# A change to a kernel

A Trainium2 kernel in Tile. Each change is traced through the code before it is run; then its result is given, and at the end why.

## The inputs

From the reference program:

~~~python
D_MODEL = 2048
BATCH = 1
SEQ = 256
DEPTH = 2
N_MIXERS = 2
BLOCK = 128
NEG_INF = -1e30
RMS_EPS = 1e-6
FOX_HEAD_DIM = 64
FOX_HEADS = D_MODEL // FOX_HEAD_DIM
FOX_WIDTH = FOX_HEADS * FOX_HEAD_DIM
FOX_IN = 4 * FOX_WIDTH + FOX_HEADS
SWA_HEAD_DIM = 64
SWA_Q_HEADS = D_MODEL // SWA_HEAD_DIM
SWA_KV_HEADS = SWA_Q_HEADS // 8
SWA_GROUP = SWA_Q_HEADS // SWA_KV_HEADS
SWA_WINDOW = 128
SWA_WIDTH = SWA_Q_HEADS * SWA_HEAD_DIM
SWA_KV_WIDTH = SWA_KV_HEADS * SWA_HEAD_DIM
SWA_IN = 2 * SWA_WIDTH + 2 * SWA_KV_WIDTH
ROPE_THETA = 500000.0
ROT_DIM = SWA_HEAD_DIM // 4
N_FOX_LAYERS = (DEPTH + 1) // 2
N_SWA_LAYERS = DEPTH // 2
kernel_name = "fox_swa_sink_interleaved_gated_hybrid"
_drawn_inputs = setup_inputs
def setup_inputs(seed: int = 0) -> dict:
    key = jax.random.key(seed)
    ks = jax.random.split(key, 10)
    x = jax.random.normal(ks[0], (BATCH, SEQ, D_MODEL), jnp.float32)
    norm_g = 1.0 + 0.02 * jax.random.normal(ks[1], (DEPTH, D_MODEL), jnp.float32)
    fox_w_in = jax.random.normal(ks[2], (N_FOX_LAYERS, D_MODEL, FOX_IN), jnp.float32) * D_MODEL ** -0.5
    fox_b_f = (jnp.linspace(1.0, 6.0, FOX_HEADS, dtype=jnp.float32)[None, :]
               + 0.1 * jax.random.normal(ks[3], (N_FOX_LAYERS, FOX_HEADS), jnp.float32))
    fox_w_out = jax.random.normal(ks[4], (N_FOX_LAYERS, FOX_WIDTH, D_MODEL), jnp.float32) * FOX_WIDTH ** -0.5
    swa_w_in = jax.random.normal(ks[5], (N_SWA_LAYERS, D_MODEL, SWA_IN), jnp.float32) * D_MODEL ** -0.5
    swa_sinks = 0.5 * jax.random.normal(ks[6], (N_SWA_LAYERS, SWA_Q_HEADS), jnp.float32)
    swa_w_out = jax.random.normal(ks[7], (N_SWA_LAYERS, SWA_WIDTH, D_MODEL), jnp.float32) * SWA_WIDTH ** -0.5
    final_g = 1.0 + 0.02 * jax.random.normal(ks[8], (D_MODEL,), jnp.float32)
    return {"x": x, "norm_g": norm_g, "fox_w_in": fox_w_in, "fox_b_f": fox_b_f,
            "fox_w_out": fox_w_out, "swa_w_in": swa_w_in, "swa_sinks": swa_sinks,
            "swa_w_out": swa_w_out, "final_g": final_g}
def setup_inputs(seed=0):
    import zlib
    import numpy as np
    out = dict(_drawn_inputs(seed))
    spreads = {}
    factors = {'norm_g': 6.62, 'swa_sinks': 60.662, 'final_g': 8.166}
    for name, (base, spread) in spreads.items():
        noise = np.random.default_rng([zlib.crc32(name.encode()), seed]).standard_normal(out[name].shape)
        drawn = base * np.exp(spread * noise) if base else spread * noise
        out[name] = __import__('jax').numpy.asarray(drawn.astype(out[name].dtype))
    for name, factor in factors.items():
        out[name] = (out[name] * factor).astype(out[name].dtype)
    return out
~~~

## The kernel

This version passes the check below.

~~~python
from contextlib import ExitStack
import numpy as np
import concourse.bass as bass
import concourse.tile as tile
from concourse import mybir
from concourse.masks import make_identity
from concourse._compat import with_exitstack
F32 = mybir.dt.float32
F32R = mybir.dt.float32r
AF = mybir.ActivationFunctionType
ALU = mybir.AluOpType
AX = mybir.AxisListType
P = 128
S = 256
D = 2048
KT = D // P
H = 32
HD = 64
KVH = 4
ROT = 16
EPS = 1e-6
HP = 200
WARM = 9
V_PARTS = (1, 1, 2, 3, 3, 3, 3)
QK_PARTS = (1, 1, 2, 4, 4, 4)
NORM0 = 82
ROWS0 = 10
FORGET = 6
FORGOT = 20
BIAS = 14
SCALE_DUE = 8
FOX_DUE = ((16, 34, 80), (32, 58, 106))
FOX_FIRST = ((46, 66, 90), (62, 82, 106))
FOX_LAST = ((14, 32, 80), (34, 72, 86))
SWA_DUE = ((16, 40, 52), (44, 64, 74))
SWA_LAST = ((26, 45, 56), (30, 56, 68))
WBUFS = 5
LOOK = WBUFS - 2
NEG = -1e30
LOWEST = -3.4e38
SCALE = HD ** -0.5
@with_exitstack
def trunk(
    ctx: ExitStack,
    tc: tile.TileContext,
    xt_d: bass.AP,
    xtok_d: bass.AP,
    g_d: bass.AP,
    bf_d: bass.AP,
    vf_d: bass.AP,
    fox_in_d: bass.AP,
    fox_out_d: bass.AP,
    swa_in_d: bass.AP,
    swa_out_d: bass.AP,
    sink_d: bass.AP,
    rope_d: bass.AP,
    tail_g_d: bass.AP,
    out_d: bass.AP,
    tail_d: bass.AP,
):
    nc = tc.nc
    def mm(*args, **kw):
        tc.keep_in_program_order(nc.tensor.matmul(*args, **kw))
    def transpose(out, in_, ident):
        tc.keep_in_program_order(nc.tensor.transpose(out, in_, ident))
    cpool = ctx.enter_context(tc.tile_pool(name="const", bufs=1))
    g_sb = cpool.tile([P, 3, KT], F32, name="g_sb")
    nc.scalar.dma_start(out=g_sb, in_=g_d)
    big = ctx.enter_context(tc.tile_pool(name="big", bufs=1))
    wpool = ctx.enter_context(tc.tile_pool(name="weights", bufs=WBUFS))
    work = ctx.enter_context(tc.tile_pool(name="work", bufs=2))
    dram = ctx.enter_context(tc.tile_pool(name="dram", bufs=1, space=bass.MemoryType.DRAM))
    ps_acc = ctx.enter_context(tc.tile_pool(name="ps_acc", bufs=4, space=bass.MemoryType.PSUM))
    ps_s = ctx.enter_context(tc.tile_pool(name="ps_s", bufs=2, space=bass.MemoryType.PSUM))
    ps_t = ctx.enter_context(tc.tile_pool(name="ps_t", bufs=1, space=bass.MemoryType.PSUM))
    ps_y = ctx.enter_context(tc.tile_pool(name="ps_y", bufs=1, space=bass.MemoryType.PSUM))
    xs = big.tile([P, KT, 2, S], F32R, name="xs")
    ys = big.tile([P, KT, 2, S], F32R, name="ys")
    xT = big.tile([P, KT, S], F32, name="xT")
    nc.scalar.dma_start(out=xT[:, 1:2, :], in_=xt_d[:, 1:2, :])
    nc.scalar.preload_act_table_set("natural_log_exp_and_others")
    clock = [0]
    due = {}
    def after(steps, fn):
        due.setdefault(clock[0] + max(steps, 1), []).append(fn)
    def tick():
        clock[0] += 1
        for fn in due.pop(clock[0], ()):
            with tc.high_priority(HP):
                fn()
    bf_sb = cpool.tile([H, 1], F32, name="bf_sb")
    nc.gpsimd.dma_start(out=bf_sb, in_=bf_d)
    ones = cpool.tile([P, P], F32, name="ones")
    nc.vector.memset(ones, 1.0)
    warm = ps_s.tile([P, 512], F32, tag="S", name="warm")
    for _ in range(WARM):
        mm(warm[:, 0:P], ones, ones, start=True, stop=True)
    def fill_where_not(ap, pattern, base, mult):
        nc.gpsimd.affine_select(
            out=ap, in_=ap, compare_op=ALU.is_ge, fill=NEG, base=base,
            pattern=pattern, channel_multiplier=mult,
        )
    def inv_rms(sums, name, columns):
        ps = ps_s.tile([P, 512], F32, tag="S", name=f"ps_{name}")
        for i, a in enumerate(sums):
            mm(ps[:, 0:S], ones, a, start=i == 0, stop=i == len(sums) - 1)
        n = S
        if columns:
            n = S + 2
            for th in range(2):
                for i, a in enumerate(sums):
                    mm(
                        ps[:, S + th : S + th + 1], a[:, th * P : (th + 1) * P], ones[:, 0:1],
                        start=i == 0, stop=i == len(sums) - 1,
                    )
        v = cpool.tile([P, S + 2], F32, tag="rms_v", name=f"v_{name}")[:, 0:n]
        nc.vector.tensor_scalar(v, ps[:, 0:n], 1.0 / D, EPS, op0=ALU.mult, op1=ALU.add)
        r = cpool.tile([P, S + 2], F32, tag="rms_r", name=f"r_{name}", bufs=2)[:, 0:n]
        nc.scalar.activation(r, v, AF.Ln)
        nc.scalar.activation(r, r, AF.Exp, scale=-0.5)
        t = cpool.tile([P, S + 2], F32, tag="rms_t", name=f"t_{name}")[:, 0:n]
        nc.vector.scalar_tensor_tensor(out=t, in0=r, scalar=-0.5, in1=r, op0=ALU.mult, op1=ALU.mult)
        nc.vector.tensor_mul(t, t, v)
        nc.vector.scalar_tensor_tensor(out=r, in0=t, scalar=1.5, in1=r, op0=ALU.add, op1=ALU.mult)
        return r
    def split_x(kt, layer):
        g = g_sb[:, layer, kt : kt + 1]
        nc.scalar.activation(xs[:, kt, 0, :], xT[:, kt, :], AF.Copy, scale=g)
        nc.vector.scalar_tensor_tensor(
            out=xs[:, kt, 1, :], in0=xT[:, kt, :], scalar=g, in1=xs[:, kt, 0, :].bitcast(F32),
            op0=ALU.mult, op1=ALU.subtract,
        )
    class Unit:
        def __init__(self, pieces, kind, consume, n=256, acts=None, halves=True, early=False, acc=None):
            self.kind, self.consume, self.n, self.halves = kind, consume, n, halves
            self.early, self.acc = early, acc or (ps_acc, "acc")
            self.acts = xs if acts is None else acts
            self.parts, kt = [], 0
            for src, sizes in pieces:
                off = 0
                for s in sizes:
                    self.parts.append((src, off, sum(sizes), kt, s))
                    off += s
                    kt += s
            assert kt == KT
            self.ps = [None, None]
    loaded = {}
    STAGES = (("row", S, 4), ("pts", 3 * P, 4), ("gt", 2 * S, 3), ("st", 6 * P, 2))
    state = {"after_norm": []}
    def load(unit, p):
        src, off, total, kt0, s = unit.parts[p]
        n = unit.n
        if off == 0:
            for tag, size, bufs in STAGES:
                if unit.early and total * n <= size:
                    raw = work.tile([P, size], F32, tag=tag, name="wraw", bufs=bufs)
                    break
            else:
                raw = wpool.tile([P, 2048], F32, tag="wraw", name="wraw", bufs=3)
            raw = raw[:, 0 : total * n].rearrange("p (k n) -> p k n", n=n)
            nc.sync.dma_start(out=raw, in_=src)
            unit.raw = raw
        raw = unit.raw[:, off : off + s, :]
        w = wpool.tile([P, 2048], F32R, tag="w", name="w")
        w = w[:, 0 : 2 * s * n].rearrange("p (k h n) -> p k h n", h=2, n=n)
        state["split"] = nc.scalar.copy(w[:, :, 0, :], raw)
        nc.vector.tensor_tensor(
            out=w[:, :, 1, :], in0=raw, in1=w[:, :, 0, :].bitcast(F32), op=ALU.subtract
        )
        loaded[unit, p] = w
    def block(unit, p, c):
        _, _, _, kt0, s = unit.parts[p]
        w, a = loaded[unit, p], unit.acts
        if p == 0:
            pool, tag = unit.acc
            unit.ps[c] = pool.tile([P, 512], F32, tag=tag, name="acc")
        n = unit.n if unit.kind == "tok" else S
        both, ps = unit.ps[c], unit.ps[c][:, 0:n]
        cs = slice(c * P, (c + 1) * P)
        def operands(i):
            kt = kt0 + i
            if unit.kind == "tok":
                return a[:, kt, 0, cs], a[:, kt, 1, cs], w[:, i]
            return w[:, i, 0, cs], w[:, i, 1, cs], a[:, kt]
        first, last = kt0 == 0, kt0 + s == KT
        ops = [operands(i) for i in range(s)]
        if unit.halves:
            for i, (sh, _, mv) in enumerate(ops):
                mm(both, sh, mv.rearrange("p h n -> p (h n)"), start=first and i == 0, stop=False)
                if i % 2:
                    tick()
            if s % 2:
                tick()
            for i, (_, sl, mv) in enumerate(ops):
                mm(ps, sl, mv[:, 0, :], start=False, stop=last and i == s - 1)
                if i % 2:
                    tick()
        else:
            for i, (sh, sl, mv) in enumerate(ops):
                mm(ps, sh, mv[:, 0, :], start=first and i == 0, stop=False)
                mm(ps, sh, mv[:, 1, :], start=False, stop=False)
                mm(ps, sl, mv[:, 0, :], start=False, stop=last and i == s - 1)
                tick()
        if p == len(unit.parts) - 1:
            unit.consume(c, unit.ps[c])
    def low_half(ps):
        s = work.tile([P, S], F32, tag="row", name="half", bufs=4)
        nc.scalar.copy(s, ps[:, S : 2 * S])
        return s
    def whole(src, kind, consume, **kw):
        return Unit([(src[q], [4, 4]) for q in range(2)], kind, consume, **kw)
    def silu(z):
        e = work.tile([P, 2, S], F32, tag="gate_e", name="gate_e", bufs=1)[:, 0 : z.shape[1], :]
        nc.scalar.activation(e, z, AF.Abs)
        nc.scalar.activation(e, e, AF.Exp, scale=-1.0)
        nc.scalar.activation(e, e, AF.Ln, bias=1.0)
        nc.vector.scalar_tensor_tensor(
            out=e, in0=z, scalar=0.0, in1=e, op0=ALU.min, op1=ALU.subtract
        )
        nc.scalar.activation(e, e, AF.Exp)
        nc.vector.tensor_mul(z, z, e)
    def gate_consumer(get_r, group, singly=False):
        def consume(c, ps):
            if c == 0:
                group.gt = work.tile([P, 2, S], F32, tag="gt", name="gt", bufs=3)
                group.gates = [None, None]
            g = group.gt[:, c, :]
            nc.vector.tensor_add(g, ps[:, 0:S], low_half(ps))
            nc.vector.tensor_mul(g, g, get_r()[:, 0:S])
            if singly:
                silu(group.gt[:, c : c + 1, :])
                group.gates[c] = g
            elif c == 1:
                silu(group.gt)
                group.gates = [group.gt[:, j, :] for j in range(2)]
        return consume
    BLK = ((slice(0, P), 0), (slice(P, 3 * P), 1))
    def biased(pss, bias, scale):
        st = work.tile([P, 2, 3 * P], F32, tag="st", name="st")
        mx = work.tile([P, 2, 2], F32, tag="mx", name="mx")
        for hh in range(2):
            for rng, qb in BLK:
                nc.vector.tensor_tensor_reduce(
                    out=st[:, hh, rng], in0=pss[hh][:, rng], in1=bias(hh, rng), scale=scale,
                    scalar=LOWEST, op0=ALU.add, op1=ALU.max, accum_out=mx[:, qb, hh : hh + 1],
                )
        return st, mx
    def exps(st, nm):
        l = work.tile([P, 2, 2], F32, tag="l", name="l")
        for hh in range(2):
            for rng, qb in BLK:
                nc.scalar.activation(
                    st[:, hh, rng], st[:, hh, rng], AF.Exp,
                    bias=nm[:, qb, hh : hh + 1], accum_out=l[:, qb, hh : hh + 1],
                )
        return l
    def normalise(st, l):
        rl = work.tile([P, 2, 2], F32, tag="rl", name="rl")
        nc.vector.reciprocal(rl, l)
        for hh in range(2):
            for rng, qb in BLK:
                nc.vector.tensor_scalar_mul(st[:, hh, rng], st[:, hh, rng], rl[:, qb, hh : hh + 1])
    TOP, BOTTOM = slice(0, HD), slice(HD, P)
    def stack_q(t):
        q2 = work.tile([P, 2, S], F32R, tag="q2", name="q2")
        for hh, (w, other) in enumerate(((TOP, BOTTOM), (BOTTOM, TOP))):
            nc.scalar.copy(q2[w, hh, :], t[w, :])
            nc.vector.tensor_sub(q2[other, hh, :], t[w, :], q2[w, hh, :].bitcast(F32))
        return q2
    def score(pss, q2, kk):
        for rng, qb in BLK:
            keys = rng.stop - rng.start
            for hh in range(2):
                q = q2[:, hh, qb * P : (qb + 1) * P]
                for part in range(2):
                    mm(
                        pss[hh][:, rng], q, kk[hh][:, part, 0:keys],
                        start=part == 0, stop=part == 1,
                    )
    class Pair:
        def __init__(self, kt, scores, v_of, gate, prepare=None):
            self.kt, self.scores, self.v_of, self.gate = kt, scores, v_of, gate
            self.prepare = prepare
            self.pts = [None, None]
        def early(self):
            self.bias = self.prepare()
        def s(self):
            self.st = self.scores()
        def t(self, hh):
            pt = ps_t.tile([P, 512], F32, tag="T", name="pt")
            for b in range(3):
                transpose(pt[:, b * P : (b + 1) * P], self.st[:, hh, b * P : (b + 1) * P], ident)
            self.pts[hh] = work.tile([P, 3 * P], F32, tag="pts", name="pts", bufs=4)
            nc.scalar.copy(self.pts[hh], pt[:, 0 : 3 * P])
        def pv(self):
            psy = ps_y.tile([P, 512], F32, tag="Y", name="psy")
            for hh in range(2):
                o = psy[hh * HD : (hh + 1) * HD, :]
                mm(o[:, 0:S], self.v_of(0, hh), self.pts[hh][:, 0:S], start=True, stop=False)
                mm(o[:, P:S], self.v_of(1, hh), self.pts[hh][:, S : 3 * P], start=False, stop=True)
            yt = work.tile([P, S], F32, tag="row", name="yt", bufs=4)
            nc.vector.tensor_mul(yt, psy[:, 0:S], self.gate())
            nc.scalar.copy(ys[:, self.kt, 0, :], yt)
            nc.vector.tensor_sub(ys[:, self.kt, 1, :], yt, ys[:, self.kt, 0, :].bitcast(F32))
        def later(self, s, t, pv):
            if self.prepare is not None:
                after(s - BIAS, self.early)
            after(s, self.s)
            after(t, lambda: self.t(0))
            after(t + 4, lambda: self.t(1))
            after(pv, self.pv)
    fox_scope = tc.tile_pool(name="fox", bufs=2)
    fox = fox_scope.__enter__()
    r0 = lambda: state["r0"]
    negc_d = dram.tile([H, 3 * P], F32, name="negc_d")
    cq = fox.tile([P, 2, H], F32, name="cq", bufs=1)
    once = fox.tile([P, 2, 3 * P], F32, tag="bc", name="once").rearrange("p a b -> p (a b)")
    ones_row, z, a = (once[0:H, i * S : (i + 1) * S] for i in range(3))
    nc.gpsimd.memset(ones_row, 1.0)
    def forget(zt):
        pt = ps_t.tile([P, 512], F32, tag="T", name="pt_z")
        for th in range(2):
            transpose(pt[0:H, th * P : (th + 1) * P], zt[:, th, :], ident)
        nc.vector.tensor_scalar_add(z, pt[0:H, 0:S], bf_sb)
        nc.scalar.activation(a, z, AF.Abs)
        nc.scalar.activation(a, a, AF.Exp, scale=-1.0)
        nc.scalar.activation(a, a, AF.Ln, bias=1.0)
        nc.vector.scalar_tensor_tensor(out=z, in0=z, scalar=0.0, in1=a, op0=ALU.min, op1=ALU.subtract)
        c = fox.tile([H, S], F32, name="c", bufs=1)
        nc.vector.tensor_tensor_scan(c, ones_row, z, 0.0, op0=ALU.mult, op1=ALU.add)
        nc.vector.tensor_scalar_mul(a, c, -1.0)
        nc.gpsimd.dma_start(out=negc_d[:, 0:P], in_=a[:, 0:P])
        nc.gpsimd.dma_start(out=negc_d[:, P : 3 * P], in_=a)
        def back():
            pt = ps_t.tile([P, 512], F32, tag="T", name="pt_c")
            for th in range(2):
                transpose(pt[:, th * H : (th + 1) * H], c[:, th * P : (th + 1) * P], ident[0:H, 0:H])
            state["forgot"] = True
            nc.vector.tensor_copy(cq, pt[:, 0 : 2 * H].rearrange("p (t h) -> p t h", t=2))
        after(FORGOT, back)
    def scaled(out, ps, scale):
        nc.scalar.activation(out, ps[:, 0:256], AF.Copy, scale=scale)
        nc.vector.scalar_tensor_tensor(
            out=out, in0=ps[:, 256:512], scalar=scale, in1=out, op0=ALU.mult, op1=ALU.add
        )
    def when_normed(fn):
        if "r0" in state:
            fn()
        else:
            state["after_norm"].append(fn)
    class FoxGroup:
        def __init__(self, g):
            self.g = g
            self.qT, self.kT = [None, None], [None, None]
        def q(self, c, ps):
            t = fox.tile([P, S], F32, tag="q", name="q", bufs=2)
            nc.vector.tensor_add(t, ps[:, 0:S], low_half(ps))
            def rest():
                nc.vector.tensor_mul(t, t, state["r08"][:, 0:S])
                self.qT[c] = stack_q(t)
            when_normed(rest)
        def k(self, c, ps):
            t = fox.tile([P, S], F32, tag="k", name="k", bufs=2)
            nc.vector.tensor_add(t, ps[:, 0:S], low_half(ps))
            when_normed(lambda: self.k_rest(c, t))
        def k_rest(self, c, t):
            nc.vector.tensor_mul(t, t, r0()[:, 0:S])
            kk = fox.tile([P, 2, 2, S], F32R, tag="kk", name="kk", bufs=2)
            for hh, (w, other) in enumerate(((TOP, BOTTOM), (BOTTOM, TOP))):
                nc.scalar.copy(kk[w, hh, 0, :], t[w, :])
                nc.scalar.copy(kk[other, hh, 0, :], t[w, :])
                high = kk[w, hh, 0, :].bitcast(F32)
                nc.vector.tensor_sub(kk[w, hh, 1, :], t[w, :], high)
                nc.vector.tensor_sub(kk[other, hh, 1, :], t[w, :], high)
            self.kT[c] = kk
            if c == 0:
                p0, p1 = self.pair(0), self.pair(1)
                for pair, d in zip((p0, p1), {0: FOX_FIRST, 7: FOX_LAST}.get(self.g, FOX_DUE)):
                    pair.later(*d)
        def v(self, c, ps):
            if c == 0:
                self.vt = fox.tile([P, 2, 256], F32, tag="vg", name="vg")
                self.vg = [None, None]
            vg = self.vg[c] = self.vt[:, c, :]
            if self.g > 0:
                scaled(vg, ps, r0()[:, S + c : S + c + 1])
                return
            if c == 0:
                state["zt"] = fox.tile([P, 2, H], F32, name="zt", bufs=1)
            zt = state["zt"][:, c, :]
            nc.scalar.copy(vg, ps[:, 0:256])
            nc.scalar.copy(zt, ps[:, 256 : 256 + H])
            def rest():
                r = r0()[:, S + c : S + c + 1]
                nc.scalar.mul(zt, zt, r)
                nc.scalar.mul(vg, vg, r)
                if c == 1:
                    after(FORGET, lambda: forget(state["zt"]))
            when_normed(rest)
        def pair(self, j):
            h0 = 4 * self.g + 2 * j
            def bias():
                assert "forgot" in state
                bc = fox.tile([P, 2, 3 * P], F32, tag="bc", name="bc")
                nc.gpsimd.dma_start(out=bc, in_=negc_d[h0 : h0 + 2, :].partition_broadcast(P))
                nc.gpsimd.tensor_add(bc, bc, fmask.unsqueeze(1).to_broadcast([P, 2, 3 * P]))
                return bc
            def scores():
                pss = [ps_s.tile([P, 512], F32, tag="S", name="ps_s") for _ in range(2)]
                kk = self.kT[j]
                score(pss, self.qT[j], (kk[:, 0], kk[:, 1]))
                bc = made.bias
                st, mx = biased(pss, lambda hh, rng: bc[:, hh, rng], 1.0)
                c2 = cq[:, :, h0 : h0 + 2]
                nc.vector.tensor_add(mx, mx, c2)
                nc.vector.tensor_sub(mx, c2, mx)
                normalise(st, exps(st, mx))
                return st
            made = Pair(
                2 * self.g + j, scores,
                lambda b, hh: self.vg[b][:, (2 * j + hh) * HD : (2 * j + hh + 1) * HD],
                lambda: self.gates[j], bias,
            )
            return made
    def cut(source, sizes):
        ends = np.cumsum(sizes).tolist()
        return [(source(b - n, b), [n]) for b, n in zip(ends, sizes)]
    units = []
    for g in range(8):
        G = FoxGroup(g)
        if g == 0:
            uv = Unit(cut(lambda a, b: vf_d[:, a:b], V_PARTS), "tok", G.v, n=256 + H, halves=False, early=True)
            uq, uk = (
                Unit(
                    cut(lambda a, b, w=fox_in_d[i, 0]: w[a // 8][:, a % 8 : a % 8 + b - a], QK_PARTS),
                    "wgt", consume, early=True, acc=acc,
                )
                for i, consume, acc in ((0, G.q, None), (1, G.k, (ps_s, "S")))
            )
            units += [uv, uq, uk, whole(fox_in_d[3, g], "wgt", gate_consumer(r0, G))]
            continue
        uq = whole(fox_in_d[0, g], "wgt", G.q)
        uk = whole(fox_in_d[1, g], "wgt", G.k)
        ug = whole(fox_in_d[3, g], "wgt", gate_consumer(r0, G))
        uv = whole(fox_in_d[2, g], "tok", G.v)
        units += [uq, uk, ug, uv]
    def out_units(src, done):
        def consumer(u):
            def consume(c, ps):
                m = 2 * u + c
                nc.vector.tensor_add(xT[:, m, :], low_half(ps), xT[:, m, :])
                nc.vector.tensor_add(xT[:, m, :], ps[:, 0:S], xT[:, m, :])
                done(m)
            return consume
        first = [
            Unit(
                [(src[u, 0], [4, 4]), (src[u, 1][:, 0:4, :], [4]), (src[u, 1][:, 4:8, :], [4])],
                "wgt", consumer(u), acts=ys,
            )
            for u in range(2)
        ]
        return first + [whole(src[u], "wgt", consumer(u), acts=ys) for u in range(2, 8)]
    def square_into(sums, m):
        s = work.tile([P, S], F32, tag="row", name="sq", bufs=4)
        nc.scalar.activation(s, xT[:, m, :], AF.Square)
        if m == 0:
            acc = cpool.tile([P, S], F32, tag="ssq", name="acc", bufs=2)
            sums.append(acc)
            nc.gpsimd.tensor_copy(acc, s)
        else:
            nc.gpsimd.tensor_add(sums[0], sums[0], s)
    sums1, sums2 = [], []
    swa = None
    def to_layer1(m):
        split_x(m, 1)
        square_into(sums1, m)
        if m == KT - 1:
            def norm():
                nonlocal swa
                fox_scope.__exit__(None, None, None)
                swa = ctx.enter_context(tc.tile_pool(name="swa", bufs=2))
                state["r1"] = r = inv_rms(sums1, "n1", True)
                rope = swa.tile([P, 2, S], F32, name="rope_c", bufs=1)
                nc.sync.dma_start(out=rope, in_=rope_d)
                nc.vector.tensor_mul(rope, rope, r[:, 0:S].unsqueeze(1).to_broadcast([P, 2, S]))
                state["rr"] = rope
                after(20, tail_residual)
            after(10, norm)
    FM = KT - 2
    tail = {}
    def tail_residual():
        pt = ps_t.tile([P, 512], F32, tag="T", name="pt_r")
        for th in range(2):
            for j in range(2):
                o = (2 * th + j) * P
                transpose(pt[:, o : o + P], xT[:, FM + j, th * P : (th + 1) * P], ident)
        tail["x"] = swa.tile([P, 2, 2 * P], F32, name="tail_x", bufs=1)
        nc.scalar.copy(tail["x"], pt.rearrange("p (t f) -> p t f", t=2))
    def to_end(m):
        square_into(sums2, m)
        nc.scalar.mul(xT[:, m, :], xT[:, m, :], g_sb[:, 2, m : m + 1])
        if m == FM - 1:
            tail["g"] = work.tile([P, 2, S], F32, tag="gate_e", name="tail_g", bufs=1)[:, 0, :]
            nc.sync.dma_start(out=tail["g"], in_=tail_g_d.partition_broadcast(P))
            def columns():
                ps = ps_s.tile([P, 512], F32, tag="S", name="ps_cols")
                for th in range(2):
                    mm(
                        ps[:, th : th + 1], sums2[0][:, th * P : (th + 1) * P], ones[:, 0:1],
                        start=True, stop=True,
                    )
                tail["ss"] = work.tile([P, 2], F32, tag="mx", name="tail_ss")
                nc.vector.tensor_scalar(
                    tail["ss"], ps[:, 0:2], 1.0 / D, EPS, op0=ALU.mult, op1=ALU.add
                )
            after(16, columns)
    def finish(th, ps):
        t = slice(th * P, (th + 1) * P)
        x = tail["x"][:, th, :]
        nc.vector.tensor_add(x, ps[:, 0 : 2 * P], x)
        sq = work.tile([P, S], F32, tag="row", name="sq_t", bufs=4)
        ss, v, r, w = (work.tile([P, 1], F32, tag=f"tail{i}", name=f"tail{i}") for i in range(4))
        nc.scalar.activation(sq, x, AF.Square, accum_out=ss)
        nc.scalar.activation(r, ss, AF.Ln, scale=1.0 / D, bias=tail["ss"][:, th : th + 1])
        nc.scalar.activation(r, r, AF.Exp, scale=-0.5)
        nc.vector.tensor_scalar(
            v, ss, 1.0 / D, tail["ss"][:, th : th + 1], op0=ALU.mult, op1=ALU.add
        )
        diag = work.tile([P, S], F32, tag="row", name="diag", bufs=4)[:, 0:P]
        nc.vector.scalar_tensor_tensor(out=w, in0=r, scalar=-0.5, in1=r, op0=ALU.mult, op1=ALU.mult)
        nc.scalar.activation(diag, ident, AF.Copy, scale=r)
        nc.vector.tensor_scalar(w, w, v, 1.5, op0=ALU.mult, op1=ALU.add)
        nc.vector.tensor_scalar_mul(diag, diag, w)
        nc.vector.tensor_mul(r, r, w)
        def scale():
            rows = ps_s.tile([P, 512], F32, tag="S", name="rows")
            mm(rows[:, 0:P], ones, diag, start=True, stop=True)
            nc.vector.scalar_tensor_tensor(
                out=x, in0=x, scalar=r, in1=tail["g"], op0=ALU.mult, op1=ALU.mult
            )
            nc.scalar.dma_start(out=tail_d[th], in_=x)
            m0 = 0
            for i, n in enumerate((2, 4, 4, 2, 2)):
                for m in range(m0, m0 + n, 2):
                    nc.vector.tensor_mul(
                        xT[:, m : m + 2, t], xT[:, m : m + 2, t],
                        rows[:, 0:P].unsqueeze(1).to_broadcast([P, 2, P]),
                    )
                eng = (nc.sync, nc.scalar)[i % 2]
                eng.dma_start(out=out_d[th, :, m0 : m0 + n, :], in_=xT[:, m0 : m0 + n, t])
                m0 += n
        if th == 0:
            after(SCALE_DUE, scale)
        else:
            scale()
    fox_units = units
    first_out = out_units(fox_out_d, to_layer1)
    r1 = lambda: state["r1"]
    hr = ROT // 2
    PARTNER = [i ^ hr if i < ROT else i for i in range(32)]
    def rotate(ps, out):
        rr = state["rr"]
        t = swa.tile([P, S], F32, tag="rot_t", name="rot_t")
        nc.vector.tensor_add(t, ps[:, 0:S], low_half(ps))
        u = swa.tile([P, S], F32, tag="rot", name="rot")
        nc.vector.stream_shuffle(u, t, PARTNER)
        nc.vector.tensor_mul(t, t, rr[:, 0, :])
        nc.vector.tensor_mul(u, u, rr[:, 1, :])
        for o, w in out:
            nc.vector.tensor_add(o, t[w, :], u[w, :])
    def swa_k(c, ps):
        if c == 0:
            state["kk"] = swa.tile([P, KVH, 2, S], F32R, name="kk", bufs=1)
        kk = state["kk"][:, 2 * c : 2 * c + 2]
        ks = swa.tile([P, 2, S], F32, name="ks", bufs=1)
        rotate(ps, [(ks[TOP, 0, :], TOP), (ks[BOTTOM, 1, :], BOTTOM)])
        nc.scalar.copy(ks[BOTTOM, 0, :], ks[TOP, 0, :])
        nc.scalar.copy(ks[TOP, 1, :], ks[BOTTOM, 1, :])
        nc.scalar.copy(kk[:, :, 0, :], ks)
        nc.vector.tensor_sub(kk[:, :, 1, :], ks, kk[:, :, 0, :].bitcast(F32))
    def swa_v(c, ps):
        if c == 0:
            state["vs"] = swa.tile([P, 2, 256], F32, name="vs", bufs=1)
        scaled(state["vs"][:, c, :], ps, r1()[:, S + c : S + c + 1])
    class SwaGroup:
        def __init__(self, u):
            self.u = u
            self.qT = [None, None]
        def q(self, c, ps):
            t = swa.tile([P, S], F32, tag="qT", name="qT")
            rotate(ps, [(t, slice(0, P))])
            self.qT[c] = stack_q(t)
            if c == 0:
                p0, p1 = self.pair(0), self.pair(1)
                for pair, d in zip((p0, p1), SWA_LAST if self.u == 7 else SWA_DUE):
                    pair.later(*d)
        def pair(self, j):
            h0 = 4 * self.u + 2 * j
            kv = self.u // 2
            def scores():
                pss = [ps_s.tile([P, 512], F32, tag="S", name="ps_s2") for _ in range(2)]
                kk = state["kk"][:, kv]
                score(pss, self.qT[j], (kk, kk))
                st, mx = biased(pss, lambda hh, rng: smask[:, rng], SCALE)
                sk = sink[:, h0 : h0 + 2].unsqueeze(1).to_broadcast([P, 2, 2])
                nc.vector.tensor_tensor(out=mx, in0=mx, in1=sk, op=ALU.max)
                nc.vector.tensor_scalar_mul(mx, mx, -1.0)
                es = work.tile([P, 2, 2], F32, tag="es", name="es")
                nc.vector.tensor_add(es, mx, sk)
                nc.scalar.activation(es, es, AF.Exp)
                l = exps(st, mx)
                nc.vector.tensor_add(l, l, es)
                normalise(st, l)
                return st
            return Pair(
                2 * self.u + j, scores,
                lambda b, hh: state["vs"][:, b, kv * HD : (kv + 1) * HD],
                lambda: self.gates[j],
            )
    swa_units = [whole(swa_in_d[8], "wgt", swa_k), whole(swa_in_d[9], "tok", swa_v)]
    for u in range(8):
        G = SwaGroup(u)
        swa_units.append(whole(swa_in_d[u], "wgt", G.q))
        swa_units.append(whole(swa_in_d[10 + u], "wgt", gate_consumer(r1, G, u == 7)))
    last_out = out_units(swa_out_d, to_end)
    last_out[7] = whole(swa_out_d[7], "tok", finish, acts=ys, halves=False)
    XP = [(0,), (1,), (2, 3), (4, 5), (6, 7), (8, 9), (10, 11), (12, 13), (14, 15)]
    XF = [3, 6, 9, 9, 12, 13, 15, 16, 19]
    def load_x(q):
        kts = XP[q]
        nc.sync.dma_start(out=xT[:, kts[0] : kts[-1] + 1, :], in_=xt_d[:, kts[0] : kts[-1] + 1, :])
    ss0 = cpool.tile([P, 2, 4], F32, name="ss0")
    def square_x(th, j):
        t = work.tile([P, 2 * S], F32, tag="gt", name="xtok", bufs=3)
        nc.sync.dma_start(out=t, in_=xtok_d[th, :, j * 512 : (j + 1) * 512])
        nc.scalar.activation(t, t, AF.Square, accum_out=ss0[:, th, j : j + 1])
    def norm0():
        v, r, w = (work.tile([P, 2], F32, tag=f"n0{i}", name=f"n0{i}", bufs=1) for i in range(3))
        nc.vector.tensor_reduce(out=v, in_=ss0, op=ALU.add, axis=AX.X)
        nc.vector.tensor_scalar(v, v, 1.0 / D, EPS, op0=ALU.mult, op1=ALU.add)
        nc.scalar.activation(r, v, AF.Ln)
        nc.scalar.activation(r, r, AF.Exp, scale=-0.5)
        nc.vector.scalar_tensor_tensor(out=w, in0=r, scalar=-0.5, in1=r, op0=ALU.mult, op1=ALU.mult)
        nc.vector.tensor_mul(w, w, v)
        rows = cpool.tile([P, S + 2], F32, tag="rms_r", name="r_n0", bufs=2)
        r1 = rows[:, S : S + 2]
        nc.vector.scalar_tensor_tensor(out=r1, in0=w, scalar=1.5, in1=r, op0=ALU.add, op1=ALU.mult)
        diag = work.tile([P, S], F32, tag="row", name="diag0", bufs=4)
        for th in range(2):
            nc.vector.tensor_scalar_mul(diag[:, th * P : (th + 1) * P], ident, r1[:, th : th + 1])
        def along_rows():
            ps = ps_t.tile([P, 512], F32, tag="T", name="ps_n0")
            mm(ps[:, 0:S], ones, diag, start=True, stop=True)
            nc.scalar.copy(rows[:, 0:S], ps[:, 0:S])
            r08 = cpool.tile([P, S], F32, name="r08")
            nc.vector.tensor_scalar_mul(r08, ps[:, 0:S], SCALE)
            state["r0"], state["r08"] = rows, r08
            for fn in state["after_norm"]:
                fn()
        after(ROWS0, along_rows)
    def in_turn(units):
        return [(u, p) for u in units for p in range(len(u.parts))]
    def out_stream(units):
        a, b = units[0:2]
        early = [(a, 0), (a, 1), (a, 2), (b, 0), (b, 1), (b, 2), (a, 3), (b, 3)]
        return early + in_turn(units[2:])
    v0, q0, k0 = fox_units[0:3]
    start = [(u, p) for p in range(3) for u in (v0, q0, k0)]
    start += [(q0, 3), (k0, 3), (v0, 3), (v0, 4), (q0, 4), (k0, 4), (v0, 5), (v0, 6), (q0, 5), (k0, 5)]
    stream = (
        start + in_turn(fox_units[3:]) + out_stream(first_out) + in_turn(swa_units) + out_stream(last_out)
    )
    fetched = [0]
    def fetch(upto):
        while fetched[0] < min(upto, len(stream)):
            load(*stream[fetched[0]])
            fetched[0] += 1
    after(NORM0, norm0)
    for q in range(len(XP)):
        if q != 1:
            load_x(q)
        for k in XP[q]:
            split_x(k, 0)
        fetch(XF[q])
    for th in range(2):
        for j in range(4):
            square_x(th, j)
    ident = cpool.tile([P, P], F32, name="ident")
    make_identity(nc, ident)
    fmask = cpool.tile([P, 3 * P], F32, name="fmask")
    nc.gpsimd.memset(fmask, 0.0)
    fill_where_not(fmask[:, 0:P], [[-1, P]], 0, 1)
    fill_where_not(fmask[:, 2 * P : 3 * P], [[-1, P]], 0, 1)
    smask = cpool.tile([P, 3 * P], F32, name="smask")
    nc.gpsimd.tensor_copy(smask, fmask)
    fill_where_not(smask[:, P : 2 * P], [[1, P]], -1, -1)
    sink = cpool.tile([P, H], F32, name="sink")
    nc.gpsimd.dma_start(out=sink, in_=sink_d.partition_broadcast(P))
    prev = None
    for i, (u, p) in enumerate(stream):
        fetch(i + 1 + LOOK)
        if u is last_out[7]:
            if p == 0:
                block(*prev, 1)
            block(u, p, 0)
            continue
        block(u, p, 0)
        if prev is not None:
            block(*prev, 1)
        prev = (u, p)
    for p in range(len(last_out[7].parts)):
        block(last_out[7], p, 1)
def _units(w, n, per):
    k, cols = w.shape
    w = w.reshape(k // P // per, per, P, cols // n, n)
    return np.ascontiguousarray(w.transpose(3, 0, 2, 1, 4))
def _rope():
    half = ROT // 2
    inv = (np.float32(500000.0) ** (-np.arange(half, dtype=np.float32) / np.float32(half))).astype(np.float32)
    ang = inv[:, None] * np.arange(S, dtype=np.float32)[None, :]
    cos, sin = np.cos(ang), np.sin(ang)
    t = np.zeros((2, 2, HD, S), np.float32)
    t[0] = 1.0
    t[0, :, :half], t[0, :, half:ROT] = cos, cos
    t[1, :, :half], t[1, :, half:ROT] = -sin, sin
    return np.ascontiguousarray(t.reshape(2, P, S).transpose(1, 0, 2))
def _layout(x, norm_g, fox_w_in, fox_b_f, fox_w_out, swa_w_in, swa_sinks, swa_w_out, final_g):
    c = np.ascontiguousarray
    x, norm_g, final_g = np.asarray(x), np.asarray(norm_g), np.asarray(final_g)
    win, wout = np.asarray(fox_w_in)[0], np.asarray(fox_w_out)[0]
    sin, sout = np.asarray(swa_w_in)[0], np.asarray(swa_w_out)[0]
    xt = x[0].T.reshape(KT, P, S).transpose(1, 0, 2)
    g = np.concatenate([norm_g, final_g[None]], 0).reshape(3, KT, P).transpose(2, 0, 1)
    fox = _units(win[:, : 4 * D], 256, 8)
    vf = np.concatenate([win[:, 2 * D : 2 * D + 256], win[:, 4 * D :]], 1).reshape(KT, P, 256 + H)
    return {
        "xt": c(xt),
        "xtok": c(x[0].reshape(2, P, D)),
        "g": c(g),
        "bf": c(np.asarray(fox_b_f).reshape(H, 1)),
        "vf": c(vf.transpose(1, 0, 2)),
        "fox_in": fox.reshape(4, 8, *fox.shape[1:]),
        "fox_out": _units(wout, 256, 8),
        "swa_in": _units(sin, 256, 8),
        "swa_out": _units(sout, 256, 8),
        "sink": c(np.asarray(swa_sinks)[0]),
        "rope": _rope(),
        "tail_g": c(final_g[-2 * P :]),
    }
def kernel(**inputs):
    import concourse.bacc as _bacc
    import concourse.tile as _tile
    from concourse import mybir as _mybir
    from concourse.bass_utils import run_bass_kernel_spmd as _run
    nc = _bacc.Bacc("TRN2", target_bir_lowering=False, num_devices=1)
    arrays, args = {}, []
    for name, a in _layout(**inputs).items():
        arrays[f"in_{name}_dram"] = a
        args.append(nc.dram_tensor(f"in_{name}_dram", a.shape, _mybir.dt.from_np(a.dtype), kind="ExternalInput").ap())
    for i, shape in enumerate(((2, P, KT - 2, P), (2, P, 2 * P))):
        args.append(nc.dram_tensor(f"out_{i}_dram", shape, F32, kind="ExternalOutput").ap())
    with _tile.TileContext(nc) as tc:
        trunk(tc, *args)
    r = _run(nc, [arrays], core_ids=[0])
    a, b = (np.asarray(r.results[0][f"out_{i}_dram"]) for i in range(2))
    a = a.transpose(0, 3, 2, 1).reshape(S, D - 2 * P)
    return np.concatenate([a, b.reshape(S, 2 * P)], 1)[None]
~~~

## The check

Each version is built for the chip and then run in the instruction-level simulator with its race detector on. The run must end, and the outputs must be finite and agree with the reference within bounds. A version can fail by a data race, a semaphore race, a deadlock, NaN or inf, wrong values, a read of memory that it has not written, or a refusal by the build. The simulator fills memory that was never written with NaN and refuses most reads of bytes that still belong to an earlier tile. Tile gives a tile its slot at its first write; tiles of one tag take their slots in the order in which the code first writes them, while other ready work may be reordered; a deadlock over slots is found when the kernel is built. The race detector takes semaphore waits and drains, with what follows from them, as order. Queue order serves between TensorE's matmuls and transposes, except in the row-tile case below; on another engine it does not order a compute instruction's write after an earlier compute instruction's read, whatever the distance. It also counts as data races, when nothing orders them, two engines on one PSUM bank and 32-partition quadrant, reads included; two matmuls from different row tiles of one tiling mode into one bank and quadrant; and two Pool instructions in which different Q7 cores both read or both write the same 16 partitions, the cores being counted from each operand's start partition. A wait on an engine's compute instruction covers its earlier compute instructions. Most reads of SBUF or PSUM bytes last written under another tensor's name are refused, padding included.

## Change 1, to the kernel above

~~~diff
--- before.py
+++ after.py
@@ -24,7 +24,7 @@
 V_PARTS = (1, 1, 2, 3, 3, 3, 3)
 QK_PARTS = (1, 1, 2, 4, 4, 4)
 NORM0 = 82
-ROWS0 = 10
+SQ_LAG = 3
 FORGET = 6
 FORGOT = 20
 BIAS = 14
@@ -44,7 +44,6 @@
     ctx: ExitStack,
     tc: tile.TileContext,
     xt_d: bass.AP,
-    xtok_d: bass.AP,
     g_d: bass.AP,
     bf_d: bass.AP,
     vf_d: bass.AP,
@@ -629,35 +628,24 @@
     def load_x(q):
         kts = XP[q]
         nc.sync.dma_start(out=xT[:, kts[0] : kts[-1] + 1, :], in_=xt_d[:, kts[0] : kts[-1] + 1, :])
-    ss0 = cpool.tile([P, 2, 4], F32, name="ss0")
-    def square_x(th, j):
-        t = work.tile([P, 2 * S], F32, tag="gt", name="xtok", bufs=3)
-        nc.sync.dma_start(out=t, in_=xtok_d[th, :, j * 512 : (j + 1) * 512])
-        nc.scalar.activation(t, t, AF.Square, accum_out=ss0[:, th, j : j + 1])
+    ssq0 = work.tile([P, 2, S], F32, tag="gate_e", name="ssq0", bufs=1)
+    def square_x(j):
+        x2 = xT[:, 2 * j : 2 * j + 2, :]
+        if j == 0:
+            nc.scalar.activation(ssq0, x2, AF.Square)
+            return
+        sq = work.tile([P, 2, S], F32, tag="gt", name="sq", bufs=3)
+        nc.scalar.activation(sq, x2, AF.Square)
+        nc.vector.tensor_add(ssq0, ssq0, sq)
+        if j == 7:
+            nc.vector.tensor_add(ssq0[:, 0, :], ssq0[:, 0, :], ssq0[:, 1, :])
     def norm0():
-        v, r, w = (work.tile([P, 2], F32, tag=f"n0{i}", name=f"n0{i}", bufs=1) for i in range(3))
-        nc.vector.tensor_reduce(out=v, in_=ss0, op=ALU.add, axis=AX.X)
-        nc.vector.tensor_scalar(v, v, 1.0 / D, EPS, op0=ALU.mult, op1=ALU.add)
-        nc.scalar.activation(r, v, AF.Ln)
-        nc.scalar.activation(r, r, AF.Exp, scale=-0.5)
-        nc.vector.scalar_tensor_tensor(out=w, in0=r, scalar=-0.5, in1=r, op0=ALU.mult, op1=ALU.mult)
-        nc.vector.tensor_mul(w, w, v)
-        rows = cpool.tile([P, S + 2], F32, tag="rms_r", name="r_n0", bufs=2)
-        r1 = rows[:, S : S + 2]
-        nc.vector.scalar_tensor_tensor(out=r1, in0=w, scalar=1.5, in1=r, op0=ALU.add, op1=ALU.mult)
-        diag = work.tile([P, S], F32, tag="row", name="diag0", bufs=4)
-        for th in range(2):
-            nc.vector.tensor_scalar_mul(diag[:, th * P : (th + 1) * P], ident, r1[:, th : th + 1])
-        def along_rows():
-            ps = ps_t.tile([P, 512], F32, tag="T", name="ps_n0")
-            mm(ps[:, 0:S], ones, diag, start=True, stop=True)
-            nc.scalar.copy(rows[:, 0:S], ps[:, 0:S])
-            r08 = cpool.tile([P, S], F32, name="r08")
-            nc.vector.tensor_scalar_mul(r08, ps[:, 0:S], SCALE)
-            state["r0"], state["r08"] = rows, r08
-            for fn in state["after_norm"]:
-                fn()
-        after(ROWS0, along_rows)
+        state["r0"] = r = inv_rms([ssq0[:, 0, :]], "n0", True)
+        r08 = cpool.tile([P, S], F32, name="r08")
+        nc.vector.tensor_scalar_mul(r08, r[:, 0:S], SCALE)
+        state["r08"] = r08
+        for fn in state["after_norm"]:
+            fn()
     def in_turn(units):
         return [(u, p) for u in units for p in range(len(u.parts))]
     def out_stream(units):
@@ -682,9 +670,10 @@
         for k in XP[q]:
             split_x(k, 0)
         fetch(XF[q])
-    for th in range(2):
-        for j in range(4):
-            square_x(th, j)
+        if q >= SQ_LAG:
+            square_x(q - SQ_LAG)
+    for j in range(len(XP) - SQ_LAG, 8):
+        square_x(j)
     ident = cpool.tile([P, P], F32, name="ident")
     make_identity(nc, ident)
     fmask = cpool.tile([P, 3 * P], F32, name="fmask")
@@ -735,7 +724,6 @@
     vf = np.concatenate([win[:, 2 * D : 2 * D + 256], win[:, 4 * D :]], 1).reshape(KT, P, 256 + H)
     return {
         "xt": c(xt),
-        "xtok": c(x[0].reshape(2, P, D)),
         "g": c(g),
         "bf": c(np.asarray(fox_b_f).reshape(H, 1)),
         "vf": c(vf.transpose(1, 0, 2)),
~~~

### Trace

1. The diff, hunk by hunk.
- Constants: `ROWS0 = 10` goes, `SQ_LAG = 3` comes.
- Signature: `xtok_d` leaves the parameter list; the last hunk drops `"xtok"` from `_layout`.
- `square_x`/`norm0`: the token-layout squares (tag "gt", `ss0`) become squares of `xT` summed in `ssq0` (work pool, tag "gate_e", bufs=1); `norm0` now calls `inv_rms` (PSUM tag "S", tags rms_v, rms_r, rms_t) and drops the n0 tiles, diag and `along_rows` (PSUM tag "T").
- Load loop: `square_x(q - 3)` for q from 3 to 8, then j = 6, 7 after it.

2. Arguments. `_layout` dict order is xt, g, bf, vf, fox_in, fox_out, swa_in, swa_out, sink, rope, tail_g, then two outputs. The signature after the change has xt_d, g_d, bf_d, vf_d, fox_in_d, fox_out_d, swa_in_d, swa_out_d, sink_d, rope_d, tail_g_d, out_d, tail_d. They match. `ROWS0` was used only in the removed `after(ROWS0, ...)`. `ss0` has no remaining reader.

3. Which columns of `xT` are squared, and are they loaded? `square_x(j)` reads kt 2j and 2j+1. At q=3, j=0 reads kt 0, 1: kt 0 came from `load_x(0)`, kt 1 from `nc.scalar.dma_start(out=xT[:, 1:2, :]...)`. q=4, j=1 reads 2, 3, loaded at q=2. q=8, j=5 reads 10, 11, loaded at q=6. Then `range(9 - 3, 8)` gives j=6 (12, 13) and j=7 (14, 15), loaded at q=7 and 8. All sixteen are covered once. Nothing writes `xT` before the first out unit, so the values are raw x, which is what the RMS wants.

4. Sum. j=0 writes the whole `ssq0`; j=1..7 add into it; at j=7 the two halves fold into `ssq0[:, 0, :]`. Partition p then holds the sum over kt of x² for feature kt·128+p, tokens along the free axis. The in-place fold reads and writes the same half elementwise at equal addresses. fp32 `tensor_tensor` has no 2-port mode by the Trainium skill's VectorE page, so no half-split order applies.

5. `inv_rms([ssq0[:, 0, :]], "n0", True)`: matmul ones [128,128] by [128,256] gives all rows the token sums; th=0, 1 each give a[:, th·128:...] by ones[:, 0:1], token sums by partition, columns 256 and 257. Each is a group with start and stop in one bank. Does the second `start` in the bank harm the first? The Trainium skill's PSUM page says first_mm clears bits, not data; each group is one matmul, so nothing accumulates later. The same function is used with one sum at layer 1. The result is r [P, 258]: rows 0:256, columns S+c, as `r0()[:, 0:S]` and `r0()[:, S + c : S + c + 1]` read.
The Newton step: t = -0.5·r², times v, plus 1.5, times r: right.

6. Names at call time. `norm0` runs in a tick, after the whole script prefix; `inv_rms`, `ones` exist. `state["after_norm"]` functions run with `r0` and `r08` both set: `rest` for q reads `state["r08"]`; k reads r0. Good. `when_normed` tests "r0" in state; it is set before r08, but the list is run after both within one call.

7. Slots of "gate_e": bufs=1, tiles `ssq0`, then `gate_e` in `silu`, then `tail_g`. `ssq0` is [P,2,256] fp32, the same size as the others. Its last reader is the third matmul of `inv_rms` in `norm0`. The first `silu` is in the gate consumer of group 0, which reads `get_r()`, so in code it must come after norm0. Does it come after? Tick 82 must fall before the first gate unit finishes, or `state["r0"]` raises KeyError.

8. Count the ticks. V unit (halves False): s ticks per block, so 16 per c, 32 in all. q and k with halves: s=1: first loop i=0 none, then s%2 gives one, second none: 1. s=2: 1+1 = 2. s=4: 2+2 = 4. So 16 per c, 32 each. v, q, k total 96; the gate unit then brings 32. Tick 82 comes inside the first three units, before the gate's consume. In the earlier version r0 came at 82+10 = 92; now at 82. Consumers before that push to `after_norm`.

9. The list at tick 82. Order in start: ... (v0,5), (v0,6), (q0,5), (k0,5), each c0 then the previous c1. Parts before (v0,5): v 0..4 = 10 , q 0..4 = 12, k 0..4 = 12, per c: 34, twice 68, less the pending c1 of (k0,4), 4 ticks: 64. Then (v0,5) c0: 67; (k0,4) c1: 71; (v0,6) c0: 74, G.v(0); (v0,5) c1: 77; (q0,5) c0: 81, G.q(0); (v0,6) c1: 82..84. So at tick 82 the list holds v0 rest and q0 rest. v c=1 rests and sets `forget` later, at tick 84+6 = 90, against 92+6 = 98 before. `forgot` at 110.

10. PSUM "S" at tick 82: bufs=2. k0 uses `acc=(ps_s, "S")`: unit.ps[0] and unit.ps[1] both come from ps_s with tag "S". So both S slots belong to k0's accumulators from p=0 on. k0 part 5 is last: its c0 block follows (v0,6) c1 and (q0,5) c1, starting after tick 84. At tick 82 both are still live: the pending matmuls of (k0,5) c0 and c1, and the readers in `G.k`, come later in program order.

11. What does `inv_rms` then ask? `ps = ps_s.tile([P, 512], F32, tag="S", ...)`, a third tile of the tag. Its first write is `mm(ps[:, 0:S], ones, a, ...)`, on TensorE, and `mm` wraps each matmul in `tc.keep_in_program_order`. The slot frees only after a k0 accumulator's last reader, `tensor_add(t, ps[:, 0:S], low_half(ps))`, which needs the matmuls of (k0,5). Those are on TensorE after the `inv_rms` matmul in program order. The matmul thus needs the slot, and the slot needs later matmuls on the same in-order queue.

12. Could k0 be done by tick 82? From step 9: after 84, (q0,5) c1 85–88 interleaves: sequence (q0,5) c0, (v0,6) c1, (k0,5) c0, (q0,5) c1, then gate c0, then (k0,5) c1. k0 c0 ends at 84+4 = 88; c1 ends at 96 or later. Step 8's totals agree: 96 ticks plus gate's c0 part. Both ends lie beyond 82. Before the change `along_rows` took tag "T", which k0 does not hold, so this demand on "S" is new. `high_priority` does not help, as program order is kept for the matmuls.
Could the `warm` tile matter? It is the first S tile; its matmuls finish at the start and it is freed for k0.

13. Remaining places. "gt" has bufs=3: `sq` (7 tiles, size 2·S, like the wraw stage users) is read by a VectorE add and freed, with no later producer. rms_r bufs=2: r_n0 and r_n1, as before. rms_v and rms_t are first used earlier than before, within const, where n1 uses the same tags; no growth.

14. Weighing. Argument order, sums and columns hold. The fault is the PSUM slot cycle: k0's two accumulators hold both "S" slots at tick 82, and `inv_rms`'s first matmul precedes their last matmuls in the kept order. It holds on every schedule and Tile finds such a cycle while building. Forecast: a deadlock over slots.

Verdict before the run: it deadlocks (chance of passing: 4 in 100).

### Result

The version deadlocked.

~~~text
DeadlockException: Deadlock detected!
Tile ps_n0_504 (needed by I-505, InstMatmult from kernel.py::62) is waiting for a slot of tag 'S' of pool 'ps_s' (bufs=2); all of that tag's slots are held by acc_299, acc_308.
Tile w_539 (needed by I-540, InstTensorCopy from kernel.py::165) is waiting for a slot of tag 'w' (without tag= or offset=, a tile's tag is its name) of pool 'weights' (bufs=5); all of that tag's slots are held by w_245, w_250, w_255, w_461, w_486.
Tile wraw_734 (needed by I-735, InstDMACopy from kernel.py::160) is waiting for a slot of tag 'wraw' (without tag= or offset=, a tile's tag is its name) of pool 'weights' (bufs=3); all of that tag's slots are held by wraw_537, wraw_629, wraw_674.
If the tiles on a line above must be live at the same time, raise bufs= for their tag or give some of them another tag.
  line 750, in kernel: with _tile.TileContext(nc) as tc:
~~~

## Trying a fix

Steps 10 to 12 found it: `ps_n0_504`, needed by I-505, waits for tag 'S' (bufs=2), held by `acc_299` and `acc_308`, k0's accumulators, whose last matmuls follow in kept order. One repair is a free PSUM tag; "T", which `along_rows` used, is idle at tick 82.

~~~diff
--- before.py
+++ after.py
@@ -100,6 +100,7 @@
             pattern=pattern, channel_multiplier=mult,
         )
-    def inv_rms(sums, name, columns):
-        ps = ps_s.tile([P, 512], F32, tag="S", name=f"ps_{name}")
+    def inv_rms(sums, name, columns, acc=(ps_s, "S")):
+        pool, tag = acc
+        ps = pool.tile([P, 512], F32, tag=tag, name=f"ps_{name}")
         for i, a in enumerate(sums):
             mm(ps[:, 0:S], ones, a, start=i == 0, stop=i == len(sums) - 1)
@@ -641,5 +642,5 @@
             nc.vector.tensor_add(ssq0[:, 0, :], ssq0[:, 0, :], ssq0[:, 1, :])
     def norm0():
-        state["r0"] = r = inv_rms([ssq0[:, 0, :]], "n0", True)
+        state["r0"] = r = inv_rms([ssq0[:, 0, :]], "n0", True, (ps_t, "T"))
         r08 = cpool.tile([P, S], F32, name="r08")
         nc.vector.tensor_scalar_mul(r08, r[:, 0:S], SCALE)
~~~

`ps_n0` becomes the first "T" tile; its only reader is a VectorE `tensor_scalar`, so it frees before `forget` takes the slot at tick 90, and no PSUM is added. Layer 1 keeps "S". The risk is the earlier timetable: `back` sets `forgot` at tick 110, while the first pair's `early`, counted from k0's c=0 end at 88, comes at 120, so the assert holds. The later-stage schedule, hidden by the deadlock, is the remaining doubt. Chance of passing: 90 in 100.

The patched version passed the check.

The run confirms that with `ps_n0` on tag "T" the build finds no further cycle and the outputs agree; the patched version was not run on a chip. The patch cures the fault: k0's matmuls no longer stand behind a matmul that waits for their slots. It gives up no part of the change. By the tick counts, a `NORM0` from 101 to 120 would also come after k0's last read, with a later norm; above 120 the gate's c0 consume, which follows tick 120, would find no `state["r0"]`. No run tested either.

## Why change 1 failed

The deciding rule comes from the message and the code: a tile's first write waits for a slot of its tag, and `keep_in_program_order` fixes TensorE order, so a matmul may not wait for a slot that only later matmuls can free.

Before the change, the tick-92 `along_rows` used tag "T", and `inv_rms` took "S" only for n1, long after k0 was done.

On a chip. The build stops while the instructions are being ordered, so no program exists and nothing reaches a chip.

The trace in hindsight. Steps 10 to 12 decided it, and the message confirms two `acc` tiles on both "S" slots.

Step 10 is false where it says that k0's part-5 c0 block "follows (v0,6) c1 and (q0,5) c1": the loop runs `block(u, p, 0)` before `block(*prev, 1)`, so it precedes `(q0,5)` c1. Step 12 states that sequence correctly but repeats the slip in "(q0,5) c1 85–88": `(k0,5)` c0 has 85 to 88, `(q0,5)` c1 has 89 to 92, gate c0 93 to 96, `(k0,5)` c1 97 to 100. Neither moves the verdict, since all lie after 82.

The pass of the patched version leaves no second fault open in the check.

To carry over. When a helper that allocates from a small PSUM tag is called at a new scheduled time, list which tiles hold that tag's slots at that tick, and whether the matmuls that would free them come later in the kept TensorE order.
